# A change to a kernel

A Trainium2 kernel in raw Bass. Each change is traced through the code before it is run; then its result is given, and at the end why.

## The inputs

From the reference program:

~~~python
D_MODEL = 1024
BATCH = 1
SEQ = 1024
DEPTH = 1
DEC_BATCH = 8
DEC_SEQ = 16
PAST_LEN = 512
CHUNK = 64
N_META = 16
HEAD_DIM = 64
FOX_HEADS = 8
SWA_HEADS = 8
SWA_KV_HEADS = 2
WINDOW = 128
WINDOW_CHUNKS = WINDOW // CHUNK
SWA_BUF = min(WINDOW, PAST_LEN)
D_FF = 4 * D_MODEL
ROPE_THETA = 10000.0
Q_BLOCK = 128
EPS = 1e-6
FORGET_BIAS_INIT = 3.0
FOX_W = FOX_HEADS * HEAD_DIM
SWA_QW = SWA_HEADS * HEAD_DIM
SWA_KVW = SWA_KV_HEADS * HEAD_DIM
IN_SIZES = (FOX_W, FOX_W, FOX_W, FOX_HEADS, SWA_QW, SWA_KVW, SWA_KVW, D_MODEL, D_MODEL)
D_IN = sum(IN_SIZES)
kernel_name = "fox_swa_sink_meta_streaming_encoder_step"
_drawn_inputs = setup_inputs
def setup_inputs(seed: int = 0) -> dict:
    key = jax.random.key(seed)
    ks = jax.random.split(key, 20)
    nrm = lambda k, shape, scale: jax.random.normal(k, shape, jnp.float32) * scale
    return {
        'x_prompt': nrm(ks[0], (BATCH, SEQ, D_MODEL), 1.0),
        'x_sample': nrm(ks[1], (DEC_BATCH, DEC_SEQ, D_MODEL), 1.0),
        'cache_fox_k': nrm(ks[2], (DEPTH, DEC_BATCH, PAST_LEN, FOX_HEADS, HEAD_DIM), 1.0),
        'cache_fox_v': nrm(ks[3], (DEPTH, DEC_BATCH, PAST_LEN, FOX_HEADS, HEAD_DIM), 1.0),
        'cache_fox_logf': jax.nn.log_sigmoid(FORGET_BIAS_INIT + nrm(ks[4], (DEPTH, DEC_BATCH, PAST_LEN, FOX_HEADS), 1.0)),
        'cache_swa_k': nrm(ks[5], (DEPTH, DEC_BATCH, SWA_BUF, SWA_KV_HEADS, HEAD_DIM), 1.0),
        'cache_swa_v': nrm(ks[6], (DEPTH, DEC_BATCH, SWA_BUF, SWA_KV_HEADS, HEAD_DIM), 1.0),
        'meta_tokens': nrm(ks[7], (N_META, D_MODEL), 1.0),
        'w_in': nrm(ks[8], (DEPTH, D_MODEL, D_IN), D_MODEL ** -0.5),
        'b_forget': FORGET_BIAS_INIT + nrm(ks[9], (DEPTH, FOX_HEADS), 0.1),
        'attn_sinks': nrm(ks[10], (DEPTH, SWA_HEADS), 0.5),
        'w_o_fox': nrm(ks[11], (DEPTH, FOX_W, D_MODEL), FOX_W ** -0.5),
        'w_o_swa': nrm(ks[12], (DEPTH, SWA_QW, D_MODEL), SWA_QW ** -0.5),
        'w_out': nrm(ks[13], (DEPTH, D_MODEL, D_MODEL), D_MODEL ** -0.5),
        'g_pre_mix': 1.0 + nrm(ks[14], (DEPTH, D_MODEL), 0.05),
        'g_post_mix': 1.0 + nrm(ks[15], (DEPTH, D_MODEL), 0.05),
        'g_pre_mlp': 1.0 + nrm(ks[16], (DEPTH, D_MODEL), 0.05),
        'g_post_mlp': 1.0 + nrm(ks[17], (DEPTH, D_MODEL), 0.05),
        'w_up': nrm(ks[18], (DEPTH, D_MODEL, D_FF), D_MODEL ** -0.5),
        'w_down': nrm(ks[19], (DEPTH, D_FF, D_MODEL), D_FF ** -0.5),
    }
def setup_inputs(seed=0):
    import zlib
    import numpy as np
    out = dict(_drawn_inputs(seed))
    spreads = {}
    factors = {'attn_sinks': 8.0}
    for name, (base, spread) in spreads.items():
        noise = np.random.default_rng([zlib.crc32(name.encode()), seed]).standard_normal(out[name].shape)
        drawn = base * np.exp(spread * noise) if base else spread * noise
        out[name] = __import__('jax').numpy.asarray(drawn.astype(out[name].dtype))
    for name, factor in factors.items():
        out[name] = (out[name] * factor).astype(out[name].dtype)
    return out
~~~

## The kernel

This version passes the check below. Parts that the changes do not touch are left out, as marked.

~~~python
from contextlib import ExitStack
import concourse.bass as bass
from concourse import mybir
P = 128
F32 = mybir.dt.float32
F32R = mybir.dt.float32r
ALU = mybir.AluOpType
ACT = mybir.ActivationFunctionType
AX_X = mybir.AxisListType.X
D = 1024
KT = D // P
META, SEQ, STREAMS, NEW = 16, 1024, 8, 16
# ... lines 13 to 15 left out
TOK = SEQ + SAMPLE
NT = META + TOK
KEYS = META + SEQ
S0 = KEYS
HEADS, DH = 8, 64
FOX_W = HEADS * DH
DFF = 4 * D
EPS = 1e-6
SCALE = DH ** -0.5
BIG = 1e30
COL_QA, COL_KA, COL_VA, COL_F = 0, FOX_W, 2 * FOX_W, 3 * FOX_W
# ... lines 27 to 30 left out
CHUNK_ALL = [(0, 400), (400, 784), (784, 1168)]
CHUNK_TOK = [(META + 384 * c, META + 384 * c + 384) for c in range(3)]
TT = TOK // P
# ... lines 34 to 39 left out
U_F = 0
# ... lines 41 to 43 left out
ITEMS = 64
# ... lines 45 to 83 left out
NORM_R = 20
TURN, V_ROUND, K_ROUND, HI = {}, {}, {}, {}
def number_rounds():
    r, hi = NORM_R, 0
# ... lines 88 to 111 left out
class Unit:
    def __init__(self, b, per=0, it=0):
        self.n = b + per * it if per else b
        self.slot = b % 2
        self.nth = b // 2 + (per // 2) * it if per else b // 2
def layer(nc, I, O, scratch):
    o_scr, sig_scr, h_scr = scratch
    keep = ExitStack()
    with keep:
        def sb(name, shape, dt=F32, ctx=keep):
            return ctx.enter_context(nc.sbuf_tensor(name, shape, dt))
        def sem(name):
            return keep.enter_context(nc.semaphore(name))
        gb = [keep.enter_context(nc.psum_tensor(f"gb{c}", [P, 512], F32)) for c in range(3)]
        sc = [keep.enter_context(nc.psum_tensor(f"sc{c}", [P, 512], F32)) for c in range(2)]
        tp = [keep.enter_context(nc.psum_tensor(f"tp{c}", [P, 512], F32)) for c in range(2)]
        po = keep.enter_context(nc.psum_tensor("po", [P, 512], F32))
        dn = [sc[0], sc[1], tp[0], tp[1]]
        hb = [po, gb[2]]
        raw = [sb(f"raw{s}", [P, 1024]) for s in range(2)]
        wh = [sb(f"wh{s}", [P, 1024], F32R) for s in range(2)]
        wl = [sb(f"wl{s}", [P, 1024], F32R) for s in range(2)]
        ident = sb("ident", [P, P])
        ident_r = sb("ident_r", [P, P], F32R)
# ... lines 136 to 139 left out
        small = sb("small", [P, 160])
        mx, nm, ssum, rinv = small[:, 0:12], small[:, 12:16], small[:, 16:20], small[:, 20:24]
        bf = small[0:8, 34:35]
        sinkb, sinkrow, nsink = small[:, 36:44], small[:, 44:45], small[:, 24:32]
        ssq, var, rv, rstd = small[:, 48:60], small[:, 60:72], small[:, 72:84], small[:, 84:96]
# ... lines 145 to 151 left out
        xt = [sb(f"xt{t}", [P, D], ctx=A1) for t in range(10)]
        gpre = sb("gpre", [P, D], ctx=A1)
# ... lines 154 to 174 left out
        lz, le, lw_, ll, ld = (sb(f"lf{c}", [8, NT], ctx=A0) for c in range(5))
        lone, cum_lf = sb("lone", [8, KEYS], ctx=A0), sb("cum_lf", [8, KEYS], ctx=A0)
# ... lines 177 to 181 left out
        PTl = sb("PTl", [P, 18 * P], F32R, A2)
# ... lines 183 to 246 left out
        yacc = sb("yacc", [P, TT * D], ctx=B3)
# ... lines 248 to 250 left out
        Mk.close()
        E1 = ExitStack()
        hend = sb("hend", [P, TT * D], ctx=E1)
# ... lines 254 to 259 stand in the diff
        Ml3 = Ml[:, :].rearrange("p (k n) -> p k n", k=KT)
        Oh3 = Oh[:, :].rearrange("p (k n) -> p k n", k=KT)
        Ol3 = Ol[:, :].rearrange("p (k n) -> p k n", k=KT)
        raw_full = [sem(f"raw_full{s}") for s in range(2)]
        w_hi, w_lo, w_part, w_half = sem("w_hi"), sem("w_lo"), sem("w_part"), sem("w_half")
        gemm_done = sem("gemm_done")
        bank_free = [sem(f"bank_free{c}") for c in range(3)]
        tp_full = sem("tp_full")
        tp_free = [sem(f"tp_free{s}") for s in range(2)]
        tp_hi = sem("tp_hi")
        sc_full, sc_free = sem("sc_full"), sem("sc_free")
# ... lines 271 to 276 stand in the diff
        zero_s, one_set, tail_zero = sem("zero_s"), sem("one_set"), sem("tail_zero")
        q_kept, k_kept, v_kept = sem("q_kept"), sem("k_kept"), sem("v_kept")
        q_zero, vm_zero, meta_lo = sem("q_zero"), sem("vm_zero"), sem("meta_lo")
# ... lines 280 to 304 left out
        def cols_of(w, c0, reg=None, step=0):
            v = w.rearrange("(k p) n -> p k n", p=P)
            cs_ = bass.ds(reg * step + c0, P) if step else slice(c0, c0 + P)
            return [(lambda d: d[:, 0:4, :], v[:, 0:4, cs_]), (lambda d: d[:, 4:8, :], v[:, 4:8, cs_])]
# ... lines 309 to 314 left out
        def load(sp, U, parts):
            if not isinstance(U.n, int) or U.n >= 2:
                sp.wait_ge(w_lo, U.n - 1)
            dst = raw[U.slot][:, :].rearrange("p (k n) -> p k n", k=KT)
            for part, src in parts:
                sp.dma_start(part(dst), src).then_inc(raw_full[U.slot], 16)
        def hi(act, U, used=None):
            act.wait_ge(raw_full[U.slot], U.nth * 32 + 32)
            if not isinstance(U.n, int) or U.n >= 2:
                act.wait_ge(gemm_done, U.n * 3 - 3 if used is None else used)
            nc.scalar.activation(wh[U.slot][:, :], raw[U.slot][:, :], ACT.Copy).then_inc(w_hi, 1)
        def hi_half(act, U, x):
            if x == 0:
                act.wait_ge(raw_full[U.slot], U.nth * 32 + 32)
                act.wait_ge(gemm_done, U.n * 3 - 3)
            nc.scalar.activation(wh[U.slot][:, 512 * x:512 * x + 512], raw[U.slot][:, 512 * x:512 * x + 512],
                                 ACT.Copy).then_inc((w_half, w_hi)[x], 1)
        def lo(pool, U):
            pool.wait_ge(w_hi, U.n + 1)
            for x in range(4):
                q = slice(256 * x, 256 * x + 256)
                nc.gpsimd.tensor_tensor(wl[U.slot][:, q], raw[U.slot][:, q], wh[U.slot][:, q].bitcast(F32),
                                        ALU.subtract).then_inc(w_lo if x == 3 else w_part, 1)
        def gemm(pe, U, c, cols, between=()):
            if c == 0:
                pe.wait_ge(w_lo, U.n + 1)
            if not isinstance(U.n, int) or U.n > 0:
                pe.wait_ge(bank_free[c], U.n)
            a, b = cols
            for k in range(KT):
                ws = slice(k * P, (k + 1) * P)
                for j, (w_, x_) in enumerate(((wh, Xh3), (wl, Xh3), (wh, Xl3))):
                    last = nc.tensor.matmul(gb[c][:, 0:b - a], w_[U.slot][:, ws], x_[:, k, a:b],
                                            start=(k == 0 and j == 0), stop=(k == KT - 1 and j == 2))
                if k % 2 and k // 2 < len(between) and k < KT - 1:
                    between[k // 2]()
            last.then_inc(gemm_done, 1)
            for f in between[KT // 2 - 1:]:
                f()
        def apart(eng):
            eng.wait_ge(cst_in, 16)
# ... lines 356 to 362 stand in the diff
        XCOL = [0] + [META + P * t for t in range(9)]
# ... lines 364 to 388 stand in the diff
                if t:
# ... lines 390 to 417 stand in the diff
            y, t1, t2, w = rstd[:, a:b], nt1[:, a:b], nt2[:, a:b], var[:, a:b]
            nc.vector.tensor_tensor(t1, y, y, ALU.mult).then_inc(x_chain, 1)
            v.wait_ge(x_chain, base + 1)
            nc.vector.tensor_tensor(t2, t1, w, ALU.mult).then_inc(x_chain, 1)
            v.wait_ge(x_chain, base + 2)
            nc.vector.tensor_scalar(t1, t2, -0.5, 1.5, ALU.mult, ALU.add).then_inc(x_chain, 1)
            v.wait_ge(x_chain, base + 3)
# ... lines 425 to 456 stand in the diff
            pe.wait_ge(id_in, 16)
            def turn(t):
# ... lines 459 to 476 stand in the diff
                self.n = b + per * it if per else b
                self.half = b // 2 + (per // 2) * it if per else b // 2
        def later(base, d):
            return Count(base[0] + d, base[1], base[2])
        def positive(x):
            return not isinstance(x, int) or x > 0
        def round_fill(pe, R, blocks, n=P, m=P):
            if positive(R.half):
                pe.wait_ge(tp_free[R.slot], R.half)
            for j, src in enumerate(blocks):
                last = nc.tensor.transpose(four(tp[R.slot])[0:n, j, 0:m], src, ident[0:m, 0:m])
            last.then_inc(tp_full, 1)
        def round_read(eng, R):
            eng.wait_ge(tp_free[R.slot], R.half + 1)
        def rounds_read(eng, Rs):
            last = [(R.slot, at(eng, R.half + 1)) for R in list({R.slot: R for R in Rs}.values())]
            apart(eng)
            for slot, n in last:
                eng.wait_ge(tp_free[slot], n)
        def chunk_slot(pe, C):
            if positive(C.n) and not (isinstance(C.n, int) and C.n < 2):
                pe.wait_ge(sc_free, C.n - 1)
            return sc[C.slot]
        def part(t, reg, size, c0=0):
            if isinstance(reg, int):
                return t[:, c0 + reg * size:c0 + reg * size + size]
            return t[:, bass.ds(reg * size + c0, size)]
        def ahead(U):
# ... lines 505 to 539 stand in the diff
            sp.dma_start(cum_rows[0:HEADS, 0:KEYS], cum_lf[:, :]).then_inc(cum_out, 16)
        def ckb_load(sp, H):
            if H >= 2:
                sp.wait_ge(sc_free, FOX_CH[8 * H - 8])
            sp.wait_ge(cum_out, 16)
            sp.dma_start(ckb[H % 2][:, :], cum_rows[H:H + 1, 0:KEYS].to_broadcast([P, KEYS])).then_inc(ckb_in[H % 2], 16)
        def parts_of(m):
            w = I["w_in"]
            if m == U_KB:
                return cols_of(w, COL_KB)
            if m == U_VB:
                return cols_of(w, COL_VB)
# ... lines 552 to 565 left out
        def fill_pe(pe, fill, units, s, a, b):
            first = sum(fill[:s])
            for n in range(first + a, first + b):
# ... lines 569 to 571 left out
                if c == 0 and k == 0:
                    pe.wait_ge(w_lo, m + 1)
                if k == 0:
                    pe.wait_ge(bank_free[c], m)
                ws = slice(k * P, (k + 1) * P)
                nc.tensor.matmul(gb[c][:, 0:x1 - x0], wh[U.slot][:, ws], Xh3[:, k, x0:x1], start=(k == 0), stop=False)
                nc.tensor.matmul(gb[c][:, 0:x1 - x0], wl[U.slot][:, ws], Xh3[:, k, x0:x1], start=False, stop=False)
                last = nc.tensor.matmul(gb[c][:, 0:x1 - x0], wh[U.slot][:, ws], Xl3[:, k, x0:x1],
                                        start=False, stop=(k == KT - 1))
                if k == KT - 1:
                    last.then_inc(gemm_done, 1)
        def unit_kept(eng, m):
            for c in range(3):
                eng.wait_ge(bank_free[c], m + 1)
        def q_keep(act, m, c, p):
            a, b = CHUNK_ALL[c]
            if c == 0 and p >= 2:
                act.wait_ge(q_kept, p - 1)
                act.wait_ge(q_hi, 8 * (p - 1))
                act.wait_ge(q_lo, 4 * (p - 1))
            gemm_wait(act, Unit(m), c)
            nc.scalar.activation(nA[p % 2][:, a:b], gb[c][:, 0:b - a], ACT.Copy, scale=-SCALE).then_inc(bank_free[c], 1)
        def k_keep(v, m, c, p):
            a, b = CHUNK_ALL[c]
            if c == 0 and p >= 1:
                v.wait_ge(k_kept, p)
                v.wait_ge(k_hi, 2 * p)
                v.wait_ge(tp_full, K_ROUND[p - 1][-1] + 1)
            gemm_wait(v, Unit(m), c)
            nc.vector.tensor_copy(nB[:, a:b], gb[c][:, 0:b - a]).then_inc(bank_free[c], 1)
        def v_keep(v, m, c, p):
            a, b = CHUNK_ALL[c]
# ... lines 604 to 606 left out
            gemm_wait(v, Unit(m), c)
            nc.vector.tensor_copy(nC[:, a:b], gb[c][:, 0:b - a]).then_inc(bank_free[c], 1)
        def vb_keep(v, c):
# ... lines 610 to 613 left out
            gemm_wait(v, Unit(U_VB), c)
            nc.vector.tensor_copy(nA[1][:, a:b], gb[c][:, 0:b - a]).then_inc(bank_free[c], 1)
        def gate_act(act, U, c, g):
            if c == 0 and positive(g):
                act.wait_ge(sig_out, g * 16)
            gemm_wait(act, U, c)
            nc.scalar.activation(sig[:, 384 * c:384 * c + 384], gb[c][:, 0:384], ACT.Tanh,
                                 scale=0.5).then_inc(bank_free[c], 1)
        def gate_store(sp, U, g):
            n = at(sp, U.n + 1)
            apart(sp)
            for c in range(3):
                sp.wait_ge(bank_free[c], n)
# ... lines 627 to 629 left out
        def rope_act(act, U, c, m, scale):
            a, b = CHUNK_ALL[c]
            gemm_wait(act, U, c)
            if positive(m):
                act.wait_ge(rope_b, m)
            for h in range(4):
                o = h ^ 1
                nc.scalar.activation(sh[32 * h:32 * h + 32, 0:b - a], gb[c][32 * o:32 * o + 32, 0:b - a],
                                     ACT.Copy, scale=scale).then_inc(rope_sh, 1)
        sh0 = u[1][:, 512:912]
        def rope_copy_act(act, U, c, m, scale):
            a, b = CHUNK_ALL[c]
            gemm_wait(act, U, c)
            if m > 6:
                act.wait_ge(rope_mv, 64 * (m - 6))
            nc.scalar.activation(sh0[:, 0:b - a], gb[c][:, 0:b - a], ACT.Copy, scale=scale).then_inc(rope_sh, 1)
# ... lines 646 to 667 left out
        def q_split_act(act, M, y):
            p, h, c0 = M // 4, M % 4 // 2, META + 512 * (M % 2)
# ... lines 670 to 676 left out
        def q_split_dve(v, M):
            p, h, c0 = M // 4, M % 4 // 2, META + 512 * (M % 2)
# ... lines 679 to 703 left out
        def fox_scores_pe(pe, n, between=None):
# ... lines 705 to 844 left out
        def fox_pe(pe):
            for s in range(STEPS):
# ... lines 847 to 850 left out
                at_ = 0
                turns = len(TURN[n]) if 0 <= n < ITEMS else 0
                for j in range(min(turns, 2)):
                    fox_turn_pe(pe, n, j)
                if s % 8 == 7 and s < ITEMS:
                    at_ = 2
                if s < ITEMS:
                    fox_scores_pe(pe, s, lambda: fill_pe(pe, FOX_FILL, FOX_FILL_UNITS, s, 0, 2))
                if turns == 3:
                    m = min(at_ + 1, fill)
                    fill_pe(pe, FOX_FILL, FOX_FILL_UNITS, s, at_, m)
                    at_ = m
                    fox_turn_pe(pe, n, 2)
                if p < 4 and t in (2, 3):
                    for r in ((0, 1) if t == 2 else (2,)):
                        m = min(at_ + 2, fill)
                        fill_pe(pe, FOX_FILL, FOX_FILL_UNITS, s, at_, m)
                        at_ = m
# ... lines 869 to 1101 left out
        def qb_split_act(act, M, y):
            u_, c0, h = M // 4, META + 2 * P * (M % 4), y // 2
# ... lines 1104 to 1110 left out
        def qb_split_dve(v, M, h):
            u_, c0 = M // 4, META + 2 * P * (M % 4)
# ... lines 1113 to 1585 left out
        def sg_load(sp, s, f, reg=None):
# ... lines 1587 to 1626 left out
        def mix_pe(pe, M, y, c):
# ... lines 1628 to 1631 left out
            for k in range(4):
                ws = slice((4 * y + k) * P, (4 * y + k + 1) * P)
# ... lines 1634 to 1665 left out
        def mix_tile_dve(v, M, between=None):
# ... lines 1667 to 1720 left out
        def out_hi(act, k):
# ... lines 1722 to 1731 left out
            nc.scalar.activation(out_hl(k, True)[0], out_raw(k)[:, :], ACT.Copy).then_inc(wo_hi, 1)
        def out_lo(eng, tt, k):
            if k == 0:
                eng.wait_ge(w_hi, U_OUT + 1)
                tt(out_hl(k, True)[1], out_raw(k)[:, :], out_hl(k, True)[0].bitcast(F32), ALU.subtract).then_inc(w_lo, 1)
                return
            eng.wait_ge(wo_hi, k)
            tt(out_hl(k, True)[1], out_raw(k)[:, :], out_hl(k, True)[0].bitcast(F32), ALU.subtract).then_inc(wo_lo[k % 2], 1)
        def out_move_act(act):
            act.wait_ge(w_lo, U_OUT + 1)
            nc.scalar.activation(out_hl(0, False)[0], out_hl(0, True)[0], ACT.Copy).then_inc(wo_moved, 1)
        def out_move_dve(v):
            nc.vector.tensor_copy(out_hl(0, False)[1], out_hl(0, True)[1]).then_inc(wo_moved, 1)
        def out_pe(pe, tiles):
# ... lines 1746 to 1750 left out
            for k in range(KT):
                if 0 in tiles:
                    if k == 0:
                        pe.wait_ge(w_lo, U_OUT + 1)
# ... lines 1755 to 1760 left out
                for t in tiles:
                    ts = slice(P * t, P * t + P)
# ... lines 1763 to 1770 left out
        def out_turn(pe, t):
            pe.wait_ge(hn_done, t + 1)
            for h in range(2):
                if t:
                    pe.wait_ge(hT_free[h], t)
                for j in range(4):
                    last = nc.tensor.transpose(four(hb[h])[:, j, :], xr[t % 2][:, P * (4 * h + j):P * (4 * h + j) + P], ident[:, :])
                last.then_inc(hT_full, 1)
        stat = small[:, 48:160]
        class Link:
            def __init__(self, at):
                self.at = at
            def do(self, v, ins):
# ... lines 1784 to 1790 stand in the diff
            link.do(v, nc.vector.tensor_scalar(w, ss, 1.0 / D, EPS, ALU.mult, ALU.add))
            nc.vector.reciprocal(r, w).then_inc(rv_done, 1)
        def norm_newton(v, y, w, t1):
            link.do(v, nc.vector.tensor_tensor(t1, y, y, ALU.mult))
            link.do(v, nc.vector.tensor_tensor(t1, t1, w, ALU.mult))
            link.do(v, nc.vector.tensor_scalar(t1, t1, -0.5, 1.5, ALU.mult, ALU.add))
            link.do(v, nc.vector.tensor_tensor(y, y, t1, ALU.mult))
        def st(c, t, n=1):
            return stat[:, 16 * (t % 2) + c:16 * (t % 2) + c + n]
        def out_act_a(act, t):
# ... lines 1801 to 1811 left out
            nc.scalar.activation(st(4, t), st(3, t), ACT.Sqrt).then_inc(sq_done, 1)
        def out_act_b(act, t):
# ... lines 1814 to 1817 left out
            nc.scalar.activation(st(11, t), st(10, t), ACT.Sqrt).then_inc(sq_done, 1)
        def stored(eng):
            eng.wait_ge(h_out[0], 16 * (TT // 2 + 1))
            eng.wait_ge(h_out[1], 16 * (TT // 2))
        def out_dve_a(v, t):
            if t == 0:
                for h in range(2):
                    v.wait_ge(dn_full, h + 1)
# ... lines 1826 to 1832 stand in the diff
            for h in range(2):
                hs = slice(512 * h, 512 * h + 512)
                if t == 0:
                    v.wait_ge(dn_kept, 2)
                    nc.vector.scalar_tensor_tensor(tb[0][:, hs], tb[0][:, hs], st(4, t), gpost[:, hs],
                                                   ALU.mult, ALU.mult).then_inc(dn_free, 1)
                    continue
                nc.vector.scalar_tensor_tensor(tb[t % 2][:, hs], dn[(2 * t + h) % 4][:, :], st(4, t), gpost[:, hs],
                                               ALU.mult, ALU.mult).then_inc(dn_free, 1)
        def out_pool(pool, t):
            pool.wait_ge(dn_free, 2 * t + 2)
            pool.wait_ge(xr_in[t % 2], 16 * (t // 2 + 1))
            nc.gpsimd.tensor_tensor(tb[t % 2][:, :], tb[t % 2][:, :], xr[t % 2][:, :], ALU.add).then_inc(h_done, 1)
# ... lines 1846 to 1852 stand in the diff
        UP_B = U_MIX + 16
        DB = 2 * TT
        WB = U_OUT + 1
        def mlp_unit(g, j, down):
            return Unit(U_MLP + 2 * j + down, 2 * GRP, g)
        def mlp_sp_early(sp, j):
            if j == 0:
                sp.wait_ge(wo_lo[1], 3)
            else:
                sp.wait_ge(w_lo, WB + 1)
            U = mlp_unit(0, j, 0)
            dst = raw[U.slot][:, :].rearrange("p (k n) -> p k n", k=KT)
            for part_, src in cols_of(I["w_up"], P * j):
                sp.dma_start(part_(dst), src).then_inc(raw_full[U.slot], 16)
        def mlp_sp(sp, g):
            first = isinstance(g, int) and g == 0
            order = ((2, 0), (0, 1), (1, 1), (3, 0), (2, 1), (3, 1)) if first else [(j, d) for j in range(GRP) for d in (0, 1)]
            for j, down in order:
# ... lines 1871 to 1875 left out
                    else:
                        sp.wait_ge(w_lo, g * GRP + (WB + j))
# ... lines 1878 to 1881 left out
                    for part_, src in parts:
                        sp.dma_start(part_(dst), src).then_inc(raw_full[U.slot], 16)
# ... lines 1884 to 1895 left out
        def mlp_hi(act, g, j, down):
            U = mlp_unit(g, j, down)
            act.wait_ge(raw_full[U.slot], U.nth * 32 + 32)
            if down:
                act.wait_ge(dn_full, g * 18 + DB)
                act.wait_ge(hT_full, 2 * TT)
                if isinstance(g, int) and g == 0:
                    stored(act)
                nc.scalar.activation(dh[:, D * j:D * j + D], raw[U.slot][:, :], ACT.Copy).then_inc(d_hi, 1)
# ... lines 1905 to 1917 left out
        def mlp_up_pe(pe, g, j, c):
# ... lines 1919 to 1925 left out
            for k in range(KT):
                ws = slice(P * k, P * k + P)
# ... lines 1928 to 1940 left out
        def mlp_up_dve(v, g, j, c):
# ... lines 1942 to 1948 left out
            nc.vector.tensor_tensor(Ul[:, us], rl2, Uh[:, us].bitcast(F32), ALU.subtract).then_inc(u_lo, 1)
# ... lines 1950 to 1966 left out
        def mlp_down_dve(v, g, t, h):
# ... lines 1968 to 1977 left out
            nc.vector.tensor_tensor(ys, dn[q % 3][:, :], ys, ALU.add).then_inc(dn_free, 1)
        def end_sp(sp):
            sp.wait_ge(gemm_done, OUT_G + 12 * NGRP)
            stored(sp)
            sp.dma_start(gend[:, :], I["g_post_mlp"].to_broadcast([P, D])).then_inc(g3_in, 16)
            for t in range(TT):
                sp.dma_start(hend[:, D * t:D * t + D], h_scr[P * t:P * t + P, :]).then_inc(x_in[t], 16)
# ... lines 1985 to 1987 left out
            sp.wait_ge(y_out, 16 * TT)
        def end_act(act, t):
            if t == 0:
                act.wait_ge(gemm_done, OUT_G + 12 * NGRP)
            else:
                act.wait_ge(sq_b, TT + t)
# ... lines 1994 to 1996 left out
            act.wait_ge(rv_done, 2 * TT + t + 1)
            nc.scalar.activation(stat[:, 62 + t:63 + t], stat[:, 52 + t:53 + t], ACT.Sqrt).then_inc(sq_done, 1)
        def end_dve(v, t):
# ... lines 2000 to 2006 stand in the diff
            nc.vector.scalar_tensor_tensor(yt, yt, one(62), gend[:, :], ALU.mult, ALU.mult).then_inc(yn_done, 1)
            if t % 2:
                v.wait_ge(yn_done, t + 1)
                v.wait_ge(x_in[t], 48 if t < 8 else 32)
                nc.vector.tensor_tensor(yt, yt, ht, ALU.add).then_inc(y_done[1], 1)
        def end_pool(pool):
            for t in range(0, TT, 2):
                yt, ht = yacc[:, D * t:D * t + D], hend[:, D * t:D * t + D]
                pool.wait_ge(yn_done, t + 1)
                pool.wait_ge(x_in[t], 48 if t < 8 else 32)
                nc.gpsimd.tensor_tensor(yt, yt, ht, ALU.add).then_inc(y_done[0], 1)
        block = keep.enter_context(nc.Block())
        def attention_done(eng):
            eng.wait_ge(kb_out, 16 * 7)
            for x in range(2):
                eng.wait_ge(o_out[x], 16 * 8)
            eng.wait_ge(qb_kept, 8)
        @block.sync
        def _(sp):
# ... lines 2026 to 2044 left out
            with sp.Fori(0, 3) as it:
                for s in range(2):
                    M = Mix(it, s)
                    load(sp, ahead(M.U), mix_parts(2 + s, it))
# ... lines 2049 to 2051 left out
            mlp_sp(sp, 0)
            with sp.Fori(1, NGRP) as g:
                mlp_sp(sp, g)
            end_sp(sp)
# ... lines 2056 to 2066 stand in the diff
                hi(act, Unit(n))
                if n == 4:
                    k_split_act(act, 0)
            fox_act(act)
# ... lines 2071 to 2076 left out
            hi(act, ahead(Sam(3, 1).U))
# ... lines 2078 to 2095 left out
            nc.scalar.activation(small[:, 156:157], ident[:, 0:1], ACT.Sqrt).then_inc(root_table, 1)
# ... lines 2097 to 2123 left out
                        mlp_hi(act, g, j + 1, 1)
            groups(act, group)
            for t in range(TT):
                end_act(act, t)
# ... lines 2128 to 2140 stand in the diff
            fox_dve(v)
            pre_dve(v)
            swa_dve(v)
            attention_done(v)
# ... lines 2145 to 2186 left out
            def group(g):
# ... lines 2188 to 2191 left out
                for t in range(TT):
                    for h in range(2):
                        mlp_down_dve(v, g, t, h)
                    if isinstance(g, int) and g > 0 and t:
                        end_dve(v, t - 1)
            groups(v, group)
# ... lines 2198 to 2206 stand in the diff
            fox_keep_pool(pool, 0, 2, k_kept, kTs, nB, 1.0)
            fox_keep_pool(pool, 0, 3, v_kept, vTs, nC, 1.0)
            fox_pool(pool)
            pre_pool(pool)
# ... lines 2211 to 2222 left out
            for h in range(HEADS):
                nc.gpsimd.tensor_copy(nselr[64:80, NEW * h:NEW * h + NEW], ident[64:80, 64:80]).then_inc(zero_s, 1)
# ... lines 2225 to 2248 left out
            def group(g):
                if not isinstance(g, int) or g > 0:
# ... lines 2251 to 2256 left out
                    if j + 1 < GRP:
                        mlp_lo(pool, g, j + 1, 1)
            groups(pool, group)
            end_pool(pool)
# ... lines 2261 to 2267 stand in the diff
            fox_pe(pe)
            pre_pe(pe)
            pe.sem_inc(sam_free, 2)
            swa_pe(pe)
            streams(pe, sam_first_pe, sam_rest_pe)
            for n, (y, c) in enumerate(FIRST_MIX):
# ... lines 2274 to 2330 left out
def kernel(**inputs):
# ... lines 2332 to 2335 left out
    arrays, I = {}, {}
    for name, a in [(n, inputs[n]) for n in _INS] + list(tables().items()):
        a = np.ascontiguousarray(a)
        arrays[f"in_{name}"] = a
        I[name] = nc.dram_tensor(f"in_{name}", a.shape, F32, kind="ExternalInput").ap()
    for name in ("w_in", "w_o_fox", "w_o_swa", "w_out", "w_up", "w_down"):
        I[name] = I[name].rearrange("o k n -> (o k) n")
# ... lines 2343 to 2352 left out
~~~

## The check

Each version is built for the chip and then run in the instruction-level simulator with its race detector on. The run must end, and the outputs must be finite and agree with the reference within bounds. A version can fail by a data race, a semaphore race, a deadlock, NaN or inf, wrong values, a read of memory that it has not written, or a refusal by the build. The simulator fills memory that was never written with NaN and refuses most reads of bytes that still belong to an earlier tile.

## Change 1, to the kernel above

~~~diff
--- before.py
+++ after.py
@@ -254,6 +254,9 @@
         gend = sb("gend", [P, D], ctx=E1)
         jend = sb("jend", [P, D], ctx=E1)
         E1.close()
+        fw = PTl[:, 8 * P:16 * P]
+        fw3 = fw.rearrange("p (k n) -> p k n", k=KT)
+        fbank = [po, gb[2], po]
         Xh3 = Xh[:, :].rearrange("p (k n) -> p k n", k=KT)
         Xl3 = Xl[:, :].rearrange("p (k n) -> p k n", k=KT)
         Mh3 = Mh[:, :].rearrange("p (k n) -> p k n", k=KT)
@@ -271,6 +274,7 @@
         cst_in, cst_r, id_in, gpre_in = sem("cst_in"), sem("cst_r"), sem("id_in"), sem("gpre_in")
         x_in = [sem(f"x_in{t}") for t in range(10)]
         g_in, ssq_done, rstd_done, x_chain = sem("g_in"), sem("ssq_done"), sem("rstd_done"), sem("x_chain")
+        bf_in, lf_low, f_zero = sem("bf_in"), sem("lf_low"), sem("f_zero")
         sq_done, xs_done, x_hi, x_lo = sem("sq_done"), sem("xs_done"), sem("x_hi"), sem("x_lo")
         lf_chain, lf_act, lf_done, cum_out = sem("lf_chain"), sem("lf_act"), sem("lf_done"), sem("cum_out")
         ckb_in = [sem(f"ckb_in{h}") for h in range(2)]
@@ -356,7 +360,7 @@
         def at(eng, x):
             return x if isinstance(x, int) else eng.snap(eng.to_reg(x))
         def gemm_wait(eng, U, c):
-            eng.wait_ge(gemm_done, U.n * 3 + (c + 1))
+            eng.wait_ge(gemm_done, first_done(U.n, c) if isinstance(U.n, int) and U.n < 2 else U.n * 3 + (c + 1))
         def four(bank):
             return bank[:, :].rearrange("p (j n) -> p j n", j=4)
         XROWS = [META] + [P] * 9
@@ -364,25 +368,28 @@
         XSRC = [I["meta_tokens"]] + [I["x_prompt"][0, P * t:P * t + P, :] for t in range(8)] + [
             I["x_sample"].rearrange("b l d -> (b l) d")]
         def norm_sp(sp):
+            def rows_in(*ts):
+                for t in ts:
+                    sp.dma_start(xt[t][0:XROWS[t], :], XSRC[t]).then_inc(x_in[t], 16)
             sp.dma_start(ident[:, :], I["cst"][:, C_ID:C_ID + P]).then_inc(id_in, 16)
-            for t in range(10):
-                sp.dma_start(xt[t][0:XROWS[t], :], XSRC[t]).then_inc(x_in[t], 16)
-                if t == FIRST - 1:
-                    sp.dma_start(gpre[:, :], I["g_pre_mix"].to_broadcast([P, D])).then_inc(gpre_in, 16)
-                    load(sp, Unit(0), cols_of(I["w_in"], COL_F))
+            rows_in(0, 1)
+            sp.dma_start(gpre[:, :], I["g_pre_mix"].to_broadcast([P, D])).then_inc(gpre_in, 16)
+            rows_in(2, 3)
+            load(sp, Unit(U_F), cols_of(I["w_in"], COL_F))
+            rows_in(4)
             load(sp, Unit(1), cols_of(I["w_in"], COL_QA))
+            rows_in(5, 6, 7, 8, 9)
+            sp.wait_ge(x_chain, 1)
+            sp.dma_start(bf, I["b_forget"].rearrange("o h -> h o")).then_inc(bf_in, 16)
             sp.dma_start(cst[:, 0:MB], I["cst"][:, C_BAND:C_BAND + MB]).then_inc(cst_in, 16)
             sp.dma_start(cst[:, MB + META:T_NSEL], I["cst"][:, C_BAND + MB:C_SEL]).then_inc(cst_in, 16)
             sp.dma_start(nC[:, 0:P], I["cst"][:, C_MASK:C_MASK + P]).then_inc(cst_in, 16)
             for a in (0, 32):
                 sp.dma_start(cst[a:a + 32, T_NSEL:T_ALL], I["cst"][0:32, C_NSEL:C_NSEL + P]).then_inc(cst_in, 16)
-            sp.wait_ge(x_chain, 1)
             sp.dma_start(sinkb, I["attn_sinks"].to_broadcast([P, HEADS])).then_inc(g_in, 16)
-            sp.dma_start(bf, I["b_forget"].rearrange("o h -> h o")).then_inc(g_in, 16)
             for h in range(HEADS):
                 row = (h % 4) * 32 + (h // 4) * 16
                 sp.dma_start(sinkrow[row:row + 16, :], I["attn_sinks"][:, h:h + 1].to_broadcast([16, 1])).then_inc(g_in, 16)
-        FIRST = 4
         def norm_act(act):
             def square(t):
                 act.wait_ge(x_in[t], 16)
@@ -390,28 +397,62 @@
                     act.wait_ge(ssq_done, t)
                 nc.scalar.activation(junk[0:XROWS[t], :], xt[t][0:XROWS[t], :], ACT.Square,
                                      accum_out=ssq[0:XROWS[t], t:t + 1]).then_inc(ssq_done, 1)
-            def root(a, b):
-                act.wait_ge(rstd_done, 1 if a == 0 else 2)
-                nc.scalar.activation(rstd[:, a:b], rv[:, a:b], ACT.Sqrt).then_inc(sq_done, 1)
-            act.wait_ge(x_chain, 1)
-            for t in range(FIRST):
-                square(t)
-            root(0, FIRST)
-            between = {0: (4, 5), 1: (6, 7), 2: (8,), 3: (9,)}
-            for t in range(10):
-                for later_ in between.get(t, ()):
-                    square(later_)
+            def root(i):
+                act.wait_ge(rstd_done, i + 1)
+                nc.scalar.activation(rstd[:, 2 * i:2 * i + 2], rv[:, 2 * i:2 * i + 2], ACT.Sqrt).then_inc(sq_done, 1)
+            def high(t):
                 n, c0 = XROWS[t], XCOL[t]
                 for h in range(2):
                     act.wait_ge(tp_full, 2 * t + h + 1)
-                    nc.scalar.activation(Xh3[:, 4 * h:4 * h + 4, c0:c0 + n], four(tp[h])[:, :, 0:n],
+                    nc.scalar.activation(Xh3[:, 4 * h:4 * h + 4, c0:c0 + n], four(x_bank(t, h))[:, :, 0:n],
                                          ACT.Copy).then_inc(x_hi, 1)
-                if t == 1:
-                    hi(act, Unit(0))
-                if t == 3:
-                    root(FIRST, 10)
-                if t == 5:
-                    hi(act, Unit(1))
+            act.wait_ge(x_chain, 1)
+            nc.scalar.activation(small[:, 33:34], small[:, 33:34], ACT.Sqrt)
+            square(0)
+            square(1)
+            root(0)
+            square(2)
+            square(3)
+            root(1)
+            high(0)
+            f_hi_act(act)
+            high(1)
+            square(4)
+            high(2)
+            hi(act, Unit(1))
+            high(3)
+            square(5)
+            root(2)
+            square(6)
+            square(7)
+            root(3)
+            high(4)
+            square(8)
+            high(5)
+            square(9)
+            root(4)
+            high(6)
+            f_low_act(act, 0)
+            high(7)
+            high(8)
+            f_low_act(act, 1)
+            high(9)
+        def f_hi_act(act):
+            act.wait_ge(raw_full[0], 32)
+            act.wait_ge(f_zero, 1)
+            nc.scalar.activation(fw3[:, :, 0:8], raw[0][:, :].rearrange("p (k n) -> p k n", k=KT)[:, :, 0:8],
+                                 ACT.Copy).then_inc(w_hi, 1)
+        def f_lo_pool(pool):
+            pool.wait_ge(w_hi, 1)
+            nc.gpsimd.tensor_tensor(fw3[:, :, 32:40], raw[0][:, :].rearrange("p (k n) -> p k n", k=KT)[:, :, 0:8],
+                                    fw3[:, :, 0:8].bitcast(F32), ALU.subtract).then_inc(w_lo, 1)
+        def hi_second(act):
+            act.wait_ge(raw_full[0], 64)
+            nc.scalar.activation(wh[0][:, :], raw[0][:, :], ACT.Copy).then_inc(w_hi, 1)
+        def first_done(n, c):
+            return 2 * c + n + 1
+        def x_bank(t, h):
+            return (sc if t % 2 else tp)[h]
         def rsqrt_dve(v, n, base, y0_ready, y0_count):
             a, b = n
             v.wait_ge(y0_ready, y0_count)
@@ -425,32 +466,63 @@
             nc.vector.tensor_tensor(y, y, t1, ALU.mult).then_inc(x_chain, 1)
             v.wait_ge(x_chain, base + 4)
         def norm_dve(v):
-            nc.vector.memset(small[:, :], 1.0).then_inc(x_chain, 1)
-            v.wait_ge(id_in, 16)
-            nc.vector.tensor_copy(ident_r[:, :], ident[:, :]).then_inc(cst_r, 1)
-            for t in range(11):
-                if t in (0, FIRST):
-                    a, b, at_ = (0, FIRST, 1) if t == 0 else (FIRST, 10, 6)
-                    v.wait_ge(ssq_done, b)
-                    nc.vector.tensor_scalar(var[:, a:b], ssq[:, a:b], 1.0 / D, EPS, ALU.mult, ALU.add).then_inc(x_chain, 1)
-                    v.wait_ge(x_chain, at_ + 1)
-                    nc.vector.reciprocal(rv[:, a:b], var[:, a:b]).then_inc(rstd_done, 1)
-                    rsqrt_dve(v, (a, b), at_ + 1, sq_done, 1 if t == 0 else 2)
-                    v.wait_ge(gpre_in, 16)
-                if t < 10:
+            def inverse(i):
+                a, b, at_ = 2 * i, 2 * i + 2, 1 + 5 * i
+                v.wait_ge(ssq_done, b)
+                nc.vector.tensor_scalar(var[:, a:b], ssq[:, a:b], 1.0 / D, EPS, ALU.mult, ALU.add).then_inc(x_chain, 1)
+                v.wait_ge(x_chain, at_ + 1)
+                nc.vector.reciprocal(rv[:, a:b], var[:, a:b]).then_inc(rstd_done, 1)
+            def newton(i):
+                rsqrt_dve(v, (2 * i, 2 * i + 2), 2 + 5 * i, sq_done, i + 1)
+            def scaled(*ts):
+                for t in ts:
                     n = XROWS[t]
                     nc.vector.scalar_tensor_tensor(xt[t][0:n, :], xt[t][0:n, :], rstd[0:n, t:t + 1], gpre[0:n, :],
                                                    ALU.mult, ALU.mult).then_inc(xs_done, 1)
-                if t >= 1:
-                    s, n, c0 = t - 1, XROWS[t - 1], XCOL[t - 1]
-                    for h in range(2):
-                        v.wait_ge(x_hi, 2 * s + h + 1)
-                        nc.vector.tensor_tensor(Xl3[:, 4 * h:4 * h + 4, c0:c0 + n], four(tp[h])[:, :, 0:n],
-                                                Xh3[:, 4 * h:4 * h + 4, c0:c0 + n].bitcast(F32),
-                                                ALU.subtract).then_inc(tp_free[h], 1)
+            def low(s):
+                n, c0 = XROWS[s], XCOL[s]
+                for h in range(2):
+                    v.wait_ge(x_hi, 2 * s + h + 1)
+                    nc.vector.tensor_tensor(Xl3[:, 4 * h:4 * h + 4, c0:c0 + n], four(x_bank(s, h))[:, :, 0:n],
+                                            Xh3[:, 4 * h:4 * h + 4, c0:c0 + n].bitcast(F32),
+                                            ALU.subtract).then_inc(tp_free[h], 1)
+            nc.vector.memset(small[:, :], 1.0).then_inc(x_chain, 1)
+            nc.vector.memset(fw.bitcast(F32), 0.0).then_inc(f_zero, 1)
+            v.wait_ge(id_in, 16)
+            nc.vector.tensor_copy(ident_r[:, :], ident[:, :]).then_inc(cst_r, 1)
+            inverse(0)
+            newton(0)
+            v.wait_ge(gpre_in, 16)
+            scaled(0, 1)
+            inverse(1)
+            low(0)
+            newton(1)
+            scaled(2, 3)
+            low(1)
+            low(2)
+            low(3)
+            inverse(2)
+            newton(2)
+            scaled(4, 5)
+            inverse(3)
+            newton(3)
+            low(4)
+            scaled(6)
+            low(5)
+            scaled(7)
+            inverse(4)
+            low(6)
+            newton(4)
+            scaled(8)
+            low(7)
+            lf_dve_z(v, 0)
+            scaled(9)
+            low(8)
+            low(9)
+            lf_dve_z(v, 1)
             v.wait_ge(cst_in, 80)
             nc.vector.tensor_scalar(mask_r[:, :], nC[:, 0:P], -1.0, None, ALU.mult).then_inc(cst_r, 1)
-            v.wait_ge(g_in, 16 * 10)
+            v.wait_ge(g_in, 16 * 9)
             nc.vector.tensor_scalar(nsink, sinkb, -1.0, None, ALU.mult).then_inc(cst_r, 1)
             nc.vector.memset(cst[:, MB:MB + META], BIG).then_inc(cst_r, 1)
         def norm_pe(pe):
@@ -459,18 +531,48 @@
                 n = XROWS[t]
                 pe.wait_ge(xs_done, t + 1)
                 for h in range(2):
-                    if t:
-                        pe.wait_ge(tp_free[h], t)
+                    if t >= 2:
+                        pe.wait_ge(tp_free[h], t - 1)
                     for j in range(4):
                         k = 4 * h + j
-                        last = nc.tensor.transpose(four(tp[h])[:, j, 0:n], xt[t][0:n, k * P:(k + 1) * P], ident[0:n, 0:n])
+                        last = nc.tensor.transpose(four(x_bank(t, h))[:, j, 0:n], xt[t][0:n, k * P:(k + 1) * P],
+                                                   ident[0:n, 0:n])
                     last.then_inc(tp_full, 1)
+            def gates(c, between=()):
+                a, b = CHUNK_ALL[c]
+                if c == 0:
+                    pe.wait_ge(w_lo, 1)
+                if c == 2:
+                    pe.wait_ge(bank_free[0], 1)
+                for k in range(KT):
+                    for j, x_ in enumerate((Xh3, Xl3)):
+                        last = nc.tensor.matmul(fbank[c][:, 0:b - a], fw3[:, k, :], x_[:, k, a:b],
+                                                start=(k == 0 and j == 0), stop=(k == KT - 1 and j == 1))
+                    if k % 2 and k // 2 < len(between):
+                        between[k // 2]()
+                last.then_inc(gemm_done, 1)
+            def first(c, between=()):
+                a, b = CHUNK_ALL[c]
+                if c == 0:
+                    pe.wait_ge(w_lo, 2)
+                if c == 2:
+                    pe.wait_ge(bank_free[1], 1)
+                for k in range(KT):
+                    ws = slice(k * P, (k + 1) * P)
+                    for j, (w_, x_) in enumerate(((wh, Xh3), (wl, Xh3), (wh, Xl3))):
+                        last = nc.tensor.matmul(gb[c][:, 0:b - a], w_[1][:, ws], x_[:, k, a:b],
+                                                start=(k == 0 and j == 0), stop=(k == KT - 1 and j == 2))
+                    if k % 2 and k // 2 < len(between):
+                        between[k // 2]()
+                last.then_inc(gemm_done, 1)
             for t in range(4):
                 turn(t)
+            turns = (((), (4, 5, 6)), ((7,), (8, 9)), ((), ()))
             for c in range(3):
                 for h in range(2):
                     pe.wait_ge(tp_free[h], 3 * c + 4)
-                gemm(pe, Unit(0), c, CHUNK_ALL[c], [lambda t=t: turn(t) for t in range(3 * c + 4, 3 * c + 7) if t < 10])
+                gates(c, [lambda t=t: turn(t) for t in turns[c][0]])
+                first(c, [lambda t=t: turn(t) for t in turns[c][1]])
         class Count:
             def __init__(self, b, per=0, it=0):
                 self.slot = b % 2
@@ -505,35 +607,46 @@
             V = Unit(0)
             V.n, V.slot, V.nth = U.n + 2, U.slot, U.nth + 1
             return V
+        def f_low_act(act, c):
+            a, b = CHUNK_ALL[c]
+            act.wait_ge(gemm_done, first_done(0, c))
+            nc.scalar.activation(le[:, a:b], fbank[c][32:40, 0:b - a], ACT.Copy).then_inc(lf_low, 1)
         def lf_dve_z(v, c):
             a, b = CHUNK_ALL[c]
-            gemm_wait(v, Unit(U_F), c)
-            nc.vector.tensor_scalar(lz[:, a:b], gb[c][0:8, 0:b - a], bf, None, ALU.add).then_inc(bank_free[c], 1)
+            if c == 0:
+                v.wait_ge(bf_in, 16)
+            v.wait_ge(lf_low, c + 1)
+            nc.vector.scalar_tensor_tensor(lz[:, a:b], fbank[c][0:8, 0:b - a], bf, le[:, a:b],
+                                           ALU.add, ALU.add).then_inc(bank_free[c], 1)
         def lf_dve(v):
             for c in range(3):
                 v.wait_ge(bank_free[c], 1)
             nc.vector.scalar_tensor_tensor(le[:, :], lz[:, :], -1.0, lz[:, :], ALU.mult, ALU.min).then_inc(lf_chain, 1)
+            nc.vector.memset(lone[:, :], 1.0).then_inc(lf_chain, 1)
             v.wait_ge(lf_act, 1)
             nc.vector.tensor_scalar(lw_[:, :], le[:, :], 1.0, None, ALU.add).then_inc(lf_chain, 1)
-            v.wait_ge(lf_chain, 2)
+            v.wait_ge(lf_chain, 3)
             nc.vector.scalar_tensor_tensor(ld[:, :], lw_[:, :], -1.0, le[:, :], ALU.add, ALU.subtract).then_inc(lf_chain, 1)
             v.wait_ge(lf_act, 2)
-            v.wait_ge(lf_chain, 3)
-            nc.vector.reciprocal(le[:, :], lw_[:, :]).then_inc(lf_chain, 1)
             v.wait_ge(lf_chain, 4)
+            nc.vector.scalar_tensor_tensor(lz[:, :], lz[:, :], 0.0, ll[:, :], ALU.min, ALU.subtract).then_inc(lf_chain, 1)
+            v.wait_ge(lf_act, 3)
             nc.vector.tensor_tensor(ld[:, :], ld[:, :], le[:, :], ALU.mult).then_inc(lf_chain, 1)
-            nc.vector.scalar_tensor_tensor(lz[:, :], lz[:, :], 0.0, ll[:, :], ALU.min, ALU.subtract).then_inc(lf_chain, 1)
             v.wait_ge(lf_chain, 6)
             nc.vector.tensor_tensor(lfq[:, :], lz[:, :], ld[:, :], ALU.add).then_inc(lf_chain, 1)
-            nc.vector.memset(lone[:, :], 1.0).then_inc(lf_chain, 1)
-            v.wait_ge(lf_chain, 8)
+            v.wait_ge(lf_chain, 7)
             nc.vector.tensor_tensor_scan(cum_lf[:, :], lone[:, :], lfq[:, 0:KEYS], 0.0,
                                          ALU.mult, ALU.add).then_inc(lf_done, 1)
         def lf_act_(act):
             act.wait_ge(lf_chain, 1)
             nc.scalar.activation(le[:, :], le[:, :], ACT.Exp).then_inc(lf_act, 1)
-            act.wait_ge(lf_chain, 2)
+            q_keep(act, 1, 2, 0)
+            act.wait_ge(lf_chain, 3)
             nc.scalar.activation(ll[:, :], lw_[:, :], ACT.Ln).then_inc(lf_act, 1)
+            hi(act, Unit(3))
+            act.wait_ge(lf_chain, 4)
+            act.wait_ge(lf_act, 2)
+            nc.scalar.activation(le[:, :], ll[:, :], ACT.Exp, scale=-1.0).then_inc(lf_act, 1)
         cum_rows = h_scr.rearrange("(x two) d -> x (two d)", two=2)
         def cum_store(sp):
             sp.wait_ge(lf_done, 1)
@@ -1784,7 +1897,7 @@
                 ins.then_inc(x_chain, 1)
                 self.at += 1
                 v.wait_ge(x_chain, self.at)
-        link = Link(11)
+        link = Link(26)
         def norm_var(v, ss, w, r, add=None):
             if add is not None:
                 link.do(v, nc.vector.tensor_tensor(ss, ss, add, ALU.add))
@@ -1826,7 +1939,7 @@
                     nc.vector.tensor_copy(tb[0][:, 512 * h:512 * h + 512], dn[h][:, :]).then_inc(dn_kept, 1)
             v.wait_ge(sq_a, 2 * t + 2)
             norm_var(v, st(0, t), st(2, t), st(3, t), st(1, t))
-            v.wait_ge(sq_done, 2 * t + 3)
+            v.wait_ge(sq_done, 2 * t + 6)
             norm_newton(v, st(4, t), st(2, t), st(5, t))
             if t >= 2:
                 v.wait_ge(h_out[t % 2], 16 * (t // 2))
@@ -1846,7 +1959,7 @@
         def out_dve_b(v, t):
             v.wait_ge(sq_b, t + 1)
             norm_var(v, st(8, t), st(9, t), st(10, t))
-            v.wait_ge(sq_done, 2 * t + 4)
+            v.wait_ge(sq_done, 2 * t + 7)
             norm_newton(v, st(11, t), st(9, t), st(12, t))
             nc.vector.scalar_tensor_tensor(xr[t % 2][:, :], tb[t % 2][:, :], st(11, t), gmlp[:, :],
                                            ALU.mult, ALU.mult).then_inc(hn_done, 1)
@@ -2000,7 +2113,7 @@
             one = lambda c: stat[:, c + t:c + t + 1]
             v.wait_ge(sq_b, TT + t + 1)
             norm_var(v, one(32), one(42), one(52))
-            v.wait_ge(sq_done, 2 * TT + 3 + t)
+            v.wait_ge(sq_done, 2 * TT + 6 + t)
             norm_newton(v, one(62), one(42), one(72))
             v.wait_ge(g3_in, 16)
             yt, ht = yacc[:, D * t:D * t + D], hend[:, D * t:D * t + D]
@@ -2056,11 +2169,11 @@
         @block.scalar
         def _(act):
             norm_act(act)
-            hi(act, Unit(2))
+            hi_second(act)
+            for c in range(2):
+                q_keep(act, 1, c, 0)
+            f_low_act(act, 2)
             lf_act_(act)
-            for c in range(3):
-                q_keep(act, 1, c, 0)
-            hi(act, Unit(3))
             for y in range(2):
                 q_split_act(act, 0, y)
             for n in (4, 5):
@@ -2128,13 +2241,13 @@
         @block.vector
         def _(v):
             norm_dve(v)
-            for c in range(3):
-                lf_dve_z(v, c)
+            lf_dve_z(v, 2)
             lf_dve(v)
+            for c in range(2):
+                k_keep(v, 2, c, 0)
             q_split_dve(v, 0)
             q_zero_dve(v, 0, DH)
-            for c in range(3):
-                k_keep(v, 2, c, 0)
+            k_keep(v, 2, 2, 0)
             k_split_dve(v, 0)
             for c in range(3):
                 v_keep(v, 3, c, 0)
@@ -2198,9 +2311,8 @@
             end_dve(v, TT - 1)
         @block.gpsimd
         def _(pool):
-            for n in range(2):
-                lo(pool, Unit(n))
-            for n in range(2, 5):
+            f_lo_pool(pool)
+            for n in range(1, 5):
                 lo(pool, Unit(n))
             fox_keep_pool(pool, 0, 1, q_kept, qTs, nA[0], -1.0)
             lo(pool, Unit(5))
@@ -2261,7 +2373,7 @@
         @block.tensor
         def _(pe):
             norm_pe(pe)
-            for n in (1, 2, 3):
+            for n in (2, 3):
                 for c in range(3):
                     gemm(pe, Unit(n), c, CHUNK_ALL[c])
             pe.wait_ge(cst_r, 2)
~~~

### Trace

1. The hunks, in order.
 - `fw`/`fw3` alias `PTl[:, 8P:16P]`; `fbank = [po, gb[2], po]`.
 - New semaphores are `bf_in`, `lf_low`, `f_zero`.
 - `gemm_wait` uses `first_done(n, c) = 2c+n+1` for units 0 and 1.
 - `norm_sp` reorders loads; `bf` moves from `g_in` to `bf_in`.
 - `norm_act` runs five pairwise `root(i)`, adds `f_hi_act`, `f_lo_pool`, `hi_second`, and alternates x turns between `tp` and `sc`.
 - `norm_dve` has five inverse/newton groups, and `lf_dve_z(0)` and `lf_dve_z(1)` move inside it.
 - `norm_pe` interleaves `gates(c)` and `first(c)`.
 - `f_low_act` is added, and `lf_dve_z`, `lf_dve` and `lf_act_` are rewritten, with `exp(-ln)` replacing the reciprocal.
 - `Link(26)` and three `sq_done` counts shift; the engine bodies are reordered.

2. Chain constants. `x_chain`: the memset gives 1, and each pair adds one (`var`) plus four (newton), so 1 + 5·5 = 26, matching `Link(26)`. For i = 4, `at_` = 21 and `rsqrt_dve` base = 22, ending at 26. `sq_done` has 5 roots rather than 2, so 2t+3 becomes 2t+6, 2t+4 becomes 2t+7, and 2·TT+3+t becomes 2·TT+6+t. `g_in` receives one `sinkb` and eight `sinkrow` DMAs, 9·16, as waited. These agree.

3. Does the norm pipeline block? `turn(2)` needs `tp_free >= 1` (`low(0)`) and `xs_done` 3. `root(1)` precedes `high(0)` on ACT, and `inverse(1)` precedes `low(0)` on DVE, so both proceed. Middle: `turn(6)` in `first(0)` needs `xs_done` 7 from `scaled(6)`, after `low(4)`; that needs `high(4)`, hence `turn(4)`, earlier on PE. `first(0)` needs `w_lo >= 2`, fed by `hi(act, Unit(1))` after `high(2)`. End: `turn(9)` needs `scaled(9)`, after `lf_dve_z(v, 0)`, which needs `f_low_act(act, 0)`, needing only `gemm_done` 1. `high(6)` and `high(7)` need turns already issued. No cycle.

4. Column coverage. Chunk 0 is columns 0..400, tiles 0 to 3, with `tp_free >= 4`; chunk 1 is 400..784, tiles 4 to 6, `>= 7`; chunk 2 is 784..1168, tiles 7 to 9, `>= 10`. Each `low` follows its `x_hi`, so both `Xh3` and `Xl3` are complete. Tile t and tile t-2 share a bank; the `tp_free[h] >= t-1` wait is `low(t-2)`. Closed by that wait. The fox rounds start at half 10, so `tp` stays consistent, and `gates(2)` has already waited for the `sc` reads of tile 9.

5. The `fw` bytes. DVE clears all 1024 columns and increments `f_zero`; ACT waits on it before columns 0:8; Pool waits `w_hi >= 1` before 32:40; PE waits `w_lo >= 1`. All stationary columns are written first. Outputs at PSUM partitions 0..7 and 32..39 start on quadrant bounds. Whether `PTl` or the `lf` tiles share bytes with live `xt` tiles depends on omitted allocation lines, so it is not judged.

6. The `lf` chain: `le` 1, `lone` 2, `lw_` 3, `ld` 4, `lz` 5, `ld` 6, `lfq` 7. ACT overwrites `le` with `exp(-ll)` after `lf_chain >= 4`, once `ld` has read the old `le`. DVE multiplies after `lf_act >= 3`. Since `ll = ln(lw_)`, `exp(-ll)` is the reciprocal to table accuracy; `ld` is a rounding residue, so the effect is tiny. The sign and the final sum are unchanged. Closed.

7. `wh[0]` in `hi_second` has no `gemm_done` wait, but unit 0 no longer reads `wh[0]`. `raw[0]` is reloaded after `w_lo >= 1`, following both readers. `hi(act, Unit(3))` waits `gemm_done >= 6`, after `first(2)`. Closed.

8. `bank_free[0]` and reuse of `po`. `gates(2)` waits `bank_free[0] >= 1`. Incrementers are `lf_dve_z(v, 0)` on DVE and `q_keep(act, 1, 0, 0)` on ACT. Can the second arrive first? It follows `high(9)`, hence `turn(9)`, hence `xs_done` 10, incremented by `scaled(9)`, which DVE runs after `lf_dve_z(v, 0)`. The Trainium skill gives VectorE a strict FIFO queue, so the DVE increment comes first. Closed.

9. `bank_free[1]` and reuse of `gb[2]`. `first(2)` waits `pe.wait_ge(bank_free[1], 1)` and then starts new sums in `gb[2]`, which `lf_dve_z(v, 1)` reads through `fbank[1]`. Incrementers are `lf_dve_z(v, 1)` and `q_keep(act, 1, 1, 0)`. Is `q_keep` held behind the DVE read? Its wait is `first_done(1, 1)` = 4, reached when `first(1)` ends. `first(1)` needs `turn(9)`: `xs_done` 10 and `tp_free >= 8`, that is `scaled(9)` and `low(7)`. On DVE, `low(8)`, `low(9)` and only then `lf_dve_z(v, 1)` follow. ACT passes `high(9)`, `hi_second` (waiting on a DMA), and `q_keep` c = 0 (count 2). None of these waits for `lf_dve_z(v, 1)`.

10. Could PE be held by something else? Before `gates(2)`, `tp_free >= 10` shows `low(9)` done, but `lf_dve_z(v, 1)` comes after it. `bank_free[0] >= 1` is about chunk 0. So the count of 1 that PE accepts may come from ACT with DVE's read of `gb[2]` pending. The earlier code had unit 1's chunk wait on `bank_free[c] >= 1` before writing, which ordered the DVE increment ahead of `q_keep`; `first(1)` has lost that wait.

11. On likely timing, after `high(9)` ACT has a 1024-column copy and a 400-column copy before `q_keep` c = 1, while DVE has about three shorter operations. DVE usually wins, so bytes may come out right; an unordered pair of increments on one semaphore remains, beside a wait for its first value.

12. `bank_free[2]`: `q_keep(act, 1, 2, 0)` was put after `lf_chain >= 1`, which follows DVE's wait on `bank_free[2] >= 1`, so that pair is ordered. Unit 2's waits of 2 need both increments and are sound.

13. Ranking: the certain structural fault is the wait on `bank_free[1]` for 1, which either DVE or ACT can satisfy. A data race on `gb[2]` follows only if ACT wins. The counts and pipeline otherwise hold; the unseen aliasing of `PTl` and the `lf` tiles remains open. The forecast is a semaphore race.

Verdict before the run: it fails with a semaphore race (chance of passing: 27 in 100).

### Result

The version failed with a semaphore race.

~~~text
SemaphoreRace: PE (I-8063) waits for semaphore $108 bank_free1 >= 1, which can be met by DVE (I-3772) (incremented it to 1) and also by Activation (I-940) (incremented it to 2): on hardware the wait may pass after either.
~~~

## Trying a fix

Steps 9 and 10 found this: the message's PE wait is `first(2)` on `bank_free1 >= 1`, DVE I-3772 is `lf_dve_z(v, 1)`, and Activation I-940 is `q_keep(act, 1, 1, 0)`. A repair must order Activation's increment after DVE's; an earlier PE wait would block `turn(9)`.

~~~diff
--- before.py
+++ after.py
@@ -2172,4 +2172,5 @@
             hi_second(act)
             for c in range(2):
+                act.wait_ge(bank_free[c], 1)
                 q_keep(act, 1, c, 0)
             f_low_act(act, 2)
~~~

Activation now increments `bank_free[0]` and `bank_free[1]` only after DVE's first increments, so PE's wait has one meaning. Both DVE reads need only `f_low_act` 0 and 1 and `high(9)`, which Activation issues earlier, so no cycle forms. No count changes. The remaining risk is a second fault, such as the `lf` tiles or `PTl` sharing bytes with live `xt` tiles in left-out allocations. Chance of passing: 77 in 100.

The patched version passed the check.

The run confirms that the patched version passes; it was not run on a chip. The patch cures the fault. It gives up overlap of `q_keep` for chunk 1 with DVE's work up to `lf_dve_z(v, 1)`; for chunk 0 step 8 already had the order. "would block `turn(9)`" holds only before that turn: a PE wait later in `first(1)` would also do. "need only" omits `root(4)` and `bf_in`. "must order" is too strong: a semaphore of its own for DVE's read would also give PE's wait one meaning.

## Why change 1 failed

The rule comes from the message: a wait must not be satisfiable by either of two unordered increments.

In the kernel before the change, `gemm` for unit 1 waited for `bank_free[c]` to reach 1 in each chunk before writing. That put DVE's increment ahead of the matmuls whose end `q_keep` awaited.

A chip could be harmed: the Trainium skill says engines synchronise only through semaphores. If Activation came first, PE could overwrite `gb[2]` under DVE's read, with wrong `lz` or a PSUM collision. That order was not run.

The trace in hindsight. The forecast of a semaphore race was right, and steps 9 and 10 decided it. Step 1 wrongly lists `f_lo_pool` and `hi_second` under `norm_act`: the Pool body calls the first, and the Activation body calls the second after `norm_act`.

Recounted: `gemm_done` runs 1 to 6 over `gates` and `first`, so `first_done(1, 1)` is 4; `turn(9)` waits for `tp_free` to reach 8, which is `low(7)`; `x_chain` ends at 26.

Step 11's claim that DVE usually wins is a timing guess, though the message's counts agree with it for this run. Step 5 left the aliasing of `PTl` and the `lf` tiles open on left-out lines; the patched version's run met no fault there.

To carry over. When two engines increment one bank semaphore and a rewrite drops the matmul wait that ordered them, check that the second increment is still ordered after the first, or after the wait that counts the first. The order may come directly or through other waits, as it did for chunk 0.
